# A change to a kernel

A Trainium2 kernel in Tile for eight cores. Each change is traced through the code before it is run; then its result is given, and at the end why.

## The inputs

From the reference program:

~~~python
D_MODEL = 1024
BATCH = 1
SEQ = 256
DEPTH = 2
HEAD_DIM = 64
N_HEADS = D_MODEL // HEAD_DIM
H_DIL = (N_HEADS * 3) // 8
H_FOX = (N_HEADS - H_DIL) // 2
H_SB = N_HEADS - H_DIL - H_FOX
DIL_PATTERNS = ((128, 1), (512, 4), (2048, 16))
BLOCK = 128
D_FF = ((8 * D_MODEL // 3 + 127) // 128) * 128
N_EXPERTS = 8
TOP_K = 2
N_DENSE = (DEPTH + 1) // 2
N_MOE = DEPTH // 2
PROJ_OUT = 3 * D_MODEL + H_FOX
EPS = 1e-6
NEG = -1e30
kernel_name = "hybrid_dilated_fox_stickbreaking_moe_block"
_drawn_inputs = setup_float32
def setup_float32(seed: int = 0) -> dict:
    key = jax.random.key(0)
    ks = jax.random.split(key, 16)
    f32 = jnp.float32
    sd = D_MODEL ** -0.5
    sf = D_FF ** -0.5
    return {
        "x": jax.random.normal(ks[0], (BATCH, SEQ, D_MODEL), f32),
        "mix_norm": 1.0 + 0.05 * jax.random.normal(ks[1], (DEPTH, D_MODEL), f32),
        "w_in": sd * jax.random.normal(ks[2], (DEPTH, D_MODEL, PROJ_OUT), f32),
        "forget_bias": 1.0 + 0.5 * jax.random.normal(ks[3], (DEPTH, H_FOX), f32),
        "head_norm": 1.0 + 0.05 * jax.random.normal(ks[4], (DEPTH, D_MODEL), f32),
        "w_out": sd * jax.random.normal(ks[5], (DEPTH, D_MODEL, D_MODEL), f32),
        "ffn_norm": 1.0 + 0.05 * jax.random.normal(ks[6], (DEPTH, D_MODEL), f32),
        "dense_w_gate": sd * jax.random.normal(ks[7], (N_DENSE, D_MODEL, D_FF), f32),
        "dense_w_up": sd * jax.random.normal(ks[8], (N_DENSE, D_MODEL, D_FF), f32),
        "dense_w_down": sf * jax.random.normal(ks[9], (N_DENSE, D_FF, D_MODEL), f32),
        "router_w": sd * jax.random.normal(ks[10], (N_MOE, D_MODEL, N_EXPERTS), f32),
        "moe_w_gate": sd * jax.random.normal(ks[11], (N_MOE, N_EXPERTS, D_MODEL, D_FF), f32),
        "moe_w_up": sd * jax.random.normal(ks[12], (N_MOE, N_EXPERTS, D_MODEL, D_FF), f32),
        "moe_w_down": sf * jax.random.normal(ks[13], (N_MOE, N_EXPERTS, D_FF, D_MODEL), f32),
        "final_norm": 1.0 + 0.05 * jax.random.normal(ks[14], (D_MODEL,), f32),
    }
def setup_float32(seed=0):
    import zlib
    import numpy as np
    out = dict(_drawn_inputs(seed))
    spreads = {}
    factors = {}
    for name, (base, spread) in spreads.items():
        noise = np.random.default_rng([zlib.crc32(name.encode()), seed]).standard_normal(out[name].shape)
        drawn = base * np.exp(spread * noise) if base else spread * noise
        out[name] = __import__('jax').numpy.asarray(drawn.astype(out[name].dtype))
    for name, factor in factors.items():
        out[name] = (out[name] * factor).astype(out[name].dtype)
    return out
def setup_inputs():
    return {k: jnp.asarray(v).astype(jnp.bfloat16) for k, v in setup_float32(0).items()}
~~~

## The kernel

This version passes the check below.

~~~python
import numpy as np
import ml_dtypes
import concourse.bass as bass
from concourse import mybir
BF = mybir.dt.bfloat16
F32 = mybir.dt.float32
FH = mybir.dt.float16
DI = mybir.DependencyInfo(mybir.DependencyClass.Sync, mybir.DependencyReason.DATA)
ACT = mybir.ActivationFunctionType
ALU = mybir.AluOpType
AX = mybir.AxisListType
CORES = ("core_a", "core_b", "hbm")
G8 = [list(range(8))]
EPS = 1e-6
NEG = -1e30
CAP = 128
NBLK = 22
SLOT_B = [8 + (c + 3) % 8 for c in range(8)]
def input_shard_spec():
    return {
        "w_out": (None, None, CORES),
        "dense_w_gate": (None, None, CORES),
        "dense_w_up": (None, None, CORES),
        "dense_w_down": (None, None, CORES),
        "moe_w_gate": (None, CORES, None, None),
        "moe_w_up": (None, CORES, None, None),
        "moe_w_down": (None, CORES, None, None),
    }
def _tables():
    q = np.arange(256)[:, None]
    k = np.arange(256)[None, :]
    d = q - k
    mult = ((d >= 0) & (d <= 128)).astype(np.float64)
    mult += (d >= 0) & (d % 4 == 0)
    mult += (d >= 0) & (d % 16 == 0)
    dil = np.where(mult > 0, np.log(np.maximum(mult, 1.0)), NEG).astype(np.float32)
    causal = np.where(d >= 0, 0.0, NEG).astype(np.float32)
    strict = np.where(d > 0, 0.0, NEG).astype(np.float32)
    def bf(m):
        return m.astype(ml_dtypes.bfloat16)
    masks = np.zeros((8, 128, 640), ml_dtypes.bfloat16)
    cst = np.zeros((8, 128, 32), np.float32)
    for c in range(8):
        sb = 1.0 if c < 5 else 0.0
        a = dil if c < 6 else causal
        a = np.concatenate([a[:128, :128], a[128:, :128]], axis=1)
        hi = bf(a)
        masks[c, :, 0:128] = bf((strict if c < 5 else causal)[:128, :128])
        masks[c, :, 128:384] = hi
        masks[c, :, 384:640] = bf(np.where(a > -1e29, a - hi.astype(np.float32), 0.0))
        cst[c, :, 0] = np.log(np.expm1(2.0 ** (-8.0 * (c + 1) / 6))) if c < 6 else 0.0
        cst[c, :, 1] = -1e4 if c < 5 else 0.0
        cst[c, 64:, 2] = sb * EPS ** 0.5
        cst[c, :, 3] = 1.0 - sb
        cst[c, :, 4] = -sb
        cst[c, :, 8 + c] = 1.0
        if c >= 6:
            cst[c, :, 16 + c - 6] = -1.0
        if c >= 5:
            cst[c, :, 21 + 2 + c - 5] = -1.0
    kk = np.arange(128)[:, None]
    kf = np.arange(128)[None, :]
    uu = np.zeros((128, 384), ml_dtypes.bfloat16)
    uu[:, 0:128] = np.eye(128)
    uu[:, 128:256] = kk <= kf
    uu[:, 256:384] = np.arange(1, 129)[None, :]
    return masks, cst, uu
class InOrder:
    def __init__(self, tc, eng):
        self._tc, self._eng = tc, eng
    def __getattr__(self, name):
        f = getattr(self._eng, name)
        def call(*a, **k):
            r = f(*a, **k)
            if hasattr(r, "ins"):
                self._tc.keep_in_program_order(r)
            return r
        return call
def kernel(tc, ins, outs):
    nc = tc.nc
    V, S, T, SP = (InOrder(tc, e) for e in (nc.vector, nc.scalar, nc.tensor, nc.sync))
    P = nc.gpsimd
    masks_np, cst_np, uu_np = _tables()
    masks_d = nc.inline_tensor(masks_np, name="attn_masks")
    cst_d = nc.inline_tensor(cst_np, name="core_consts")
    uu_d = nc.inline_tensor(uu_np, name="tri_consts")
    pid = nc.sync.partition_id()
    x = ins["x"]
    w_in = ins["w_in"]
    with tc.sbuf_pool(name="wt", bufs=1) as W, tc.sbuf_pool(name="act", bufs=1) as A, \
            tc.sbuf_pool(name="tmp", bufs=2) as B, tc.psum_pool(name="ps", bufs=1) as PS:
        def bank(i, shape, dtype=F32, name=None):
            return PS.tile(shape, dtype, tag=f"bank{i}", name=name or f"bank{i}")
        def after(d, anchor):
            if anchor is not None:
                tc.add_manual_dep(d.ins, anchor.ins.name, DI, reason="pace")
            return d
        xin = A.tile([128, 2, 1024], BF, name="xin", tag="g0")
        cold = W.tile([128, 256], BF, name="cold")
        V.memset(cold[:], 0.0)
        pcold = bank(7, [128, 256])
        for _ in range(10):
            T.matmul(pcold[:], cold[:, 0:128], cold[:], start=True, stop=True)
        uu = W.tile([128, 640], BF, name="uu")
        S.dma_start(out=uu[:, 0:128], in_=uu_d[:, 0:128])
        S.dma_start(out=xin[:, 1, :], in_=x[0, 128:256, :])
        wf = [W.tile([128, 8, 5], BF, name=f"wf{l}") for l in range(2)]
        S.preload_act_table_set("natural_log_exp_and_others")
        SP.dma_start(out=xin[:, 0, :], in_=x[0, 0:128, :])
        ident, U0, U1 = uu[:, 0:128], uu[:, 128:384], uu[:, 128:256]
        iota1, blk = uu[:, 384:512], uu[:, 512:640]
        onescol = uu[:, 256:257]
        offA = pid * 64
        offB = 512 + ((pid + 3) % 8) * 64
        wq, wk, wv, wo = [], [], [], []
        for l in range(2):
            wqk = W.tile([128, 2, 8, 128], BF, name=f"wqk{l}", tag=f"wqk{l}")
            wq.append(wqk[:, 0])
            wk.append(wqk[:, 1])
            wv.append(W.tile([128, 8, 128], BF, name=f"wv{l}"))
            wo.append(W.tile([128, 8, 128], BF, name=f"wo{l}"))
        cst = W.tile([128, 32], F32, name="cst")
        masks = W.tile([128, 1152], BF, name="masks")
        gv8 = W.tile([8, 128], BF, name="gv8")
        hng = W.tile([128, 2], BF, name="hng")
        def win_loads(l):
            src = w_in[l].rearrange("(k p) e -> p k e", p=128)
            return [(dst[:, :, 64 * s_:64 * s_ + 64], src[:, :, bass.ds(off + j * 1024, 64)])
                    for j, dst in ((2, wv[l]), (1, wk[l]), (0, wq[l])) for s_, off in ((0, offA), (1, offB))]
        def load_wf(l, anchor=None):
            src = w_in[l].rearrange("(k p) e -> p k e", p=128)
            after(SP.dma_start(out=wf[l][:], in_=src[:, :, 3072:3077]), anchor)
        def load_wo(l, anchor=None):
            src = ins["w_out"][l].rearrange("(h p) m -> p h m", p=64)
            after(SP.dma_start(out=wo[l][0:64, :, :], in_=src[:, 0:8, :]), anchor)
            after(SP.dma_start(out=wo[l][64:128, 0:5, :], in_=src[:, 11:16, :]), anchor)
            after(SP.dma_start(out=wo[l][64:128, 5:8, :], in_=src[:, 8:11, :]), anchor)
        SP.dma_start(out=gv8[:], in_=ins["mix_norm"][0].rearrange("(k p) -> k p", p=128))
        for n_, (o_, i_) in enumerate(win_loads(0)):
            SP.dma_start(out=o_, in_=i_)
            if n_ == 1:
                load_wf(0)
        pidg = P.partition_id()
        offAg = pidg * 64
        offBg = 512 + ((pidg + 3) % 8) * 64
        P.dma_start(out=cst[:], in_=cst_d[bass.ds(pidg, 1), :, :].rearrange("a p f -> (a p) f"))
        fb = W.tile([128, 2, 5], BF, name="fb")
        P.dma_start(out=fb[:], in_=ins["forget_bias"][:, :].partition_broadcast(128))
        msrc = masks_d[bass.ds(pid, 1), :, :].rearrange("a p f -> (a p) f")
        SP.dma_start(out=masks[:, 128:768], in_=msrc)
        SP.dma_start(out=uu[:, 128:256], in_=uu_d[:, 128:256])
        SP.dma_start(out=iota1, in_=uu_d[:, 256:384])
        gown = W.tile([128, 4], BF, name="gown")
        for l in range(2):
            P.dma_start(out=hng[0:64, l:l + 1], in_=ins["head_norm"][l, bass.ds(offAg, 64)].rearrange("(p o) -> p o", o=1))
            P.dma_start(out=hng[64:128, l:l + 1], in_=ins["head_norm"][l, bass.ds(offBg, 64)].rearrange("(p o) -> p o", o=1))
        for j, (nm, l) in enumerate((("mix_norm", 1), ("ffn_norm", 0), ("ffn_norm", 1))):
            P.dma_start(out=gown[:, j:j + 1], in_=ins[nm][l, bass.ds(pidg * 128, 128)].rearrange("(p o) -> p o", o=1))
        load_wo(0)
        wg0 = W.tile([128, 8, 352], BF, name="wg0", tag="wg0")
        wu0 = W.tile([128, 8, 352], BF, name="wu0", tag="wu0")
        wd0 = W.tile([128, 8, 3, 128], BF, name="wd0", tag="wd0")
        SP.dma_start(out=wg0[:], in_=ins["dense_w_gate"][0].rearrange("(k p) f -> p k f", p=128))
        SP.dma_start(out=wu0[:], in_=ins["dense_w_up"][0].rearrange("(k p) f -> p k f", p=128))
        dsrc = ins["dense_w_down"][0].rearrange("(c r) m -> c r m", r=352)
        SP.dma_start(out=wd0[:, :, 0:2, :], in_=dsrc[:, 0:256, :].rearrange("c (p j) m -> p c j m", j=2))
        rwb = W.tile([128, 8], BF, name="rwb")
        P.dma_start(out=rwb[:], in_=ins["router_w"][0, bass.ds(pidg * 128, 128), :])
        gfin = W.tile([128, 128], BF, name="gfin")
        P.dma_start(out=gfin[:], in_=ins["final_norm"][bass.ds(pidg * 128, 128)].partition_broadcast(128))
        wge = W.tile([128, 8, 2816], BF, name="wge")
        wue = W.tile([128, 8, 2816], BF, name="wue")
        wde_tags = [f"wde{i}" for i in range(7)] + ["wqk0", "wg0", "wu0", "wd0"]
        wde = []
        sg = ins["moe_w_gate"][0, 0].rearrange("(k p) f -> p k f", p=128)
        su = ins["moe_w_up"][0, 0].rearrange("(k p) f -> p k f", p=128)
        sd = ins["moe_w_down"][0, 0].rearrange("(b p) m -> p b m", p=128)
        chunks = []
        for g in range(6):
            f0, f1 = g * 512, min(2816, g * 512 + 512)
            for kh in range(2):
                chunks.append((wge[:, 4 * kh:4 * kh + 4, f0:f1], sg[:, 4 * kh:4 * kh + 4, f0:f1]))
            for kh in range(2):
                chunks.append((wue[:, 4 * kh:4 * kh + 4, f0:f1], su[:, 4 * kh:4 * kh + 4, f0:f1]))
            for b in range(4 * g, min(22, 4 * g + 4), 2):
                chunks.append((b, sd[:, b:b + 2, :]))
        def prefetch(n, anchor=None):
            while n > 0 and chunks:
                dst, src, *half = chunks.pop(0)
                if isinstance(dst, int):
                    wd_t = W.tile([128, 2, 1024], BF, name=f"wde_t{dst // 2}", tag=wde_tags[dst // 2])
                    wde.append(wd_t)
                    dst = wd_t[:]
                if n == 0.5 and not half:
                    m = dst.shape[1] // 2
                    chunks.insert(0, (dst[:, m:], src[:, m:], True))
                    dst, src, half = dst[:, 0:m], src[:, 0:m], [True]
                n -= 0.5 if half else 1
                after(SP.dma_start(out=dst, in_=src), anchor)
        class Exchange:
            def __init__(self, outs_, sems):
                self.cm = tc.collective(replica_groups=G8, shared_outs=[o[:] for o in outs_], sems=sems)
                self.cc, self.n, self.incs = self.cm.__enter__(), 0, []
            def gather(self, out, in_, pat, **kw):
                sem = self.cc.sems[self.n]
                self.n += 1
                k = dict(rearrange=pat) if kw.get("a2a") else dict(repeat=pat)
                inc = self.cc.remote_dma_broadcast_einops(out, in_, remote_sem=sem, **k)
                self.incs.append((sem, inc))
            def wait(self, *tiles):
                for (sem, inc), t_ in zip(self.incs, tiles):
                    self.cc.wait_inc(sem, inc, acquire=[t_[:]])
                self.incs = []
            def close(self):
                self.cm.__exit__(None, None, None)
        prefetch(1)
        ones = W.tile([128, 256], F32, name="ones")
        V.memset(ones[:], 1.0)
        V.memset(uu[:, 256:384], 1.0)
        V.memset(blk, 0.0)
        for h_ in range(2):
            V.memset(uu[64 * h_:64 * h_ + 64, 512 + 64 * h_:576 + 64 * h_], 1.0 / 64)
        V.memset(masks[:, 0:128], 0.0)
        V.memset(masks[:, 1024:1088], 1.0)
        P.tensor_scalar(masks[:, 1088:1152], ones[:, 0:64], cst[:, 3:4], None, op0=ALU.mult)
        P.tensor_scalar(masks[:, 768:896], ones[:, 0:128], cst[:, 4:5], None, op0=ALU.mult)
        P.tensor_scalar(masks[:, 896:1024], masks[:, 128:256], 0.0, None, op0=ALU.is_equal)
        P.tensor_tensor(masks[:, 896:1024], masks[:, 896:1024], ident, op=ALU.add)
        P.tensor_scalar(masks[:, 896:1024], masks[:, 896:1024], cst[:, 4:5], None, op0=ALU.mult)
        eps_t = W.tile([128, 1], F32, name="eps_t")
        V.memset(eps_t[:], EPS)
        identf = W.tile([128, 128], F32, name="identf")
        identh = W.tile([128, 128], FH, name="identh")
        g32 = W.tile([128, 8], F32, name="g32")
        gown32 = W.tile([128, 3], F32, name="gown32")
        hng32 = W.tile([128, 2], F32, name="hng32")
        wsel = [W.tile([128, 8, 2], BF, name=f"wsel{l}") for l in range(2)]
        wf_s = [W.tile([128, 8, 2], F32, name=f"wfs{l}") for l in range(2)]
        fbs = [W.tile([128, 2], F32, name=f"fbs{l}") for l in range(2)]
        def forget_cols(l):
            for j in range(2):
                sel = cst[:, 16 + 5 * j:21 + 5 * j]
                t5 = B.tile([128, 8, 5], F32, tag="t5", name="t5")
                V.tensor_tensor(t5[:], wf[l][:], sel.unsqueeze(1).to_broadcast([128, 8, 5]), op=ALU.mult)
                V.tensor_reduce(wf_s[l][:, :, j], t5[:], axis=AX.X, op=ALU.add)
                t6 = B.tile([128, 5], F32, tag="t6", name="t6")
                V.tensor_tensor(t6[:], fb[:, l, :], sel, op=ALU.mult)
                V.tensor_reduce(fbs[l][:, j:j + 1], t6[:], axis=AX.X, op=ALU.add)
            V.tensor_tensor(fbs[l][:], fbs[l][:], cst[:, 0:2], op=ALU.add)
            V.tensor_copy(wsel[l][:], wf_s[l][:])
        def warm(n, b=7, src=None):
            ps = bank(b, [128, 512])
            for _ in range(n):
                T.matmul(ps[:], ident, uu[:, 0:512] if src is None else src, start=True, stop=True)
        def rstd(out, ss, scale):
            tmp = B.tile([128, 8], F32, tag="rs", name="rs")
            n = ss.shape[-1]
            S.activation(tmp[:, 0:n], ss, ACT.Ln, bias=eps_t[:], scale=scale)
            S.activation(out, tmp[:, 0:n], ACT.Exp, scale=-0.5)
        def bcast_r(r_tok, ps, name):
            for t in range(2):
                T.matmul(ps[:, t * 128:(t + 1) * 128], r_tok[:, t:t + 1].to_broadcast([128, 128]), identf[:],
                         start=True, stop=True)
            R = A.tile([128, 256], F32, name=name, tag="R")
            V.tensor_copy(R[:], ps[:, 0:256])
            return R
        ss0 = A.tile([128, 2], F32, name="ss0")
        junk = A.tile([128, 1024], BF, name="junk", tag="k2")
        for t in range(2):
            S.activation(junk[:], xin[:, t, :], ACT.Square, accum_out=ss0[:, t:t + 1])
        r0 = A.tile([128, 2], F32, name="r0")
        rstd(r0[:], ss0[:], 1.0 / 1024)
        ghT = A.tile([128, 8, 256], FH, name="ghT0", tag="g1")
        V.tensor_copy(identf[:], ident)
        V.tensor_copy(identh[:], ident)
        pts = [bank(i, [128, 2, 256], BF) for i in range(4)]
        pgt = bank(4, [128, 8], BF)
        for t in range(2):
            for k in range(8):
                T.transpose(pts[k // 2][:, k % 2, t * 128:(t + 1) * 128], xin[:, t, k * 128:(k + 1) * 128], ident)
            if t == 0:
                T.transpose(pgt[:], gv8[:], ident[0:8, 0:8])
        V.tensor_copy(g32[:], pgt[:])
        hT = A.tile([128, 256], F32, name="hT_x", tag="hA")
        for k in range(8):
            V.tensor_scalar(ghT[:, k, :], pts[k // 2][:, k % 2, :], g32[:, k:k + 1], None, op0=ALU.mult)
        pxo = bank(5, [128, 256], BF)
        pidt = nc.tensor.partition_id()
        for t in range(2):
            T.transpose(pxo[:, t * 128:(t + 1) * 128], xin[:, t, bass.ds(pidt * 128, 128)], ident)
        S.copy(hT[:], pxo[:])
        warm(2, 7, xin[:, 1, 0:512])
        mB0, mB1 = masks[:, 128:256], masks[:, 0:128]
        mA, mL = masks[:, 256:512], masks[:, 512:768]
        def mask_t(ps, m0, m1, first):
            for b, m_ in enumerate((m0, m1, m0)):
                T.matmul(ps[:, b * 128:(b + 1) * 128], m_, ident, start=(first and b == 0), stop=False)
        def mask_z():
            zT = bank(4, [128, 384])
            mask_t(zT, mB0, mB1, True)
            return zT
        def mask_rest():
            sA, sB, zF, aT = (bank(i, [128, 384]) for i in (2, 3, 5, 6))
            for m_ in (mA, mL):
                T.matmul(sA[:, 0:256], ident, m_, start=(m_ is mA), stop=False)
                T.matmul(sA[:, 256:384], ident, m_[:, 0:128], start=False, stop=False)
            T.matmul(sB[:, 128:384], ident, masks[:, 0:256], start=True, stop=False)
            T.matmul(sB[:, 0:128], ident, mB0, start=False, stop=False)
            mask_t(zF, mB0, mB1, True)
            for m_ in (mA, mL):
                mask_t(aT, m_[:, 0:128], m_[:, 128:256], m_ is mA)
            return sA, sB, zF, aT
        def gh_bufs(name):
            return (A.tile([128, 8, 256], FH, name=f"ghT_{name}", tag=("g0" if name == "f0" else "g4")),
                    A.tile([128, 8, 2], F32, name=f"ssa_{name}"))
        def attention(l, ghT, r_tok, hcur):
            if l == 1:
                zT = mask_z()
                sA, sB, zF, aT = mask_rest()
            pv = bank(1, [128, 2, 130])
            def value_mm(ts=(0, 1)):
                for t in ts:
                    for k in range(8):
                        T.matmul(pv[:, t, 0:128], ghT[:, k, t * 128:(t + 1) * 128], wv[l][:, k, :],
                                 start=(k == 0), stop=(k == 7))
            vt = A.tile([128, 2, 128], FH, name=f"v{l}", tag="v")
            def value_out():
                for t in range(2):
                    S.mul(vt[:, t, :], pv[:, t, 0:128], r_tok[:, t:t + 1])
            if l == 0:
                forget_cols(0)
                value_mm()
                R = bcast_r(r_tok, bank(6, [128, 256]), "R0")
            y = A.tile([128, 2, 2], F32, name=f"y{l}", tag="y")
            ym = A.tile([128, 2, 2], F32, name=f"ym{l}", tag="ym")
            lf = A.tile([128, 2, 2], FH, name=f"lf{l}", tag="lf")
            def forget_mm():
                for t in range(2):
                    for k in range(8):
                        T.matmul(pv[:, t, 128:130], ghT[:, k, t * 128:(t + 1) * 128], wsel[l][:, k, :],
                                 start=(k == 0), stop=(k == 7))
            def forget_in():
                for t in range(2):
                    V.scalar_tensor_tensor(y[:, t, :], pv[:, t, 128:130], r_tok[:, t:t + 1], fbs[l][:], op0=ALU.mult, op1=ALU.add)
                V.tensor_scalar(ym[:], y[:], 40.0, None, op0=ALU.min)
            def forget_exp():
                S.activation(ym[:], ym[:], ACT.Exp)
            def forget_ln():
                S.activation(ym[:], ym[:], ACT.Ln, bias=ones[:, 0:1])
                V.tensor_tensor(lf[:], y[:], ym[:], op=ALU.max)
            if l == 1:
                forget_mm()
                forget_in()
                forget_exp()
            else:
                value_out()
            if l == 1:
                R = bcast_r(r_tok, bank(7, [128, 256]), "R1")
                forget_ln()
            pk, pq = bank(7, [128, 256]), bank(0, [128, 256])
            for ps, w in ((pk, wk[l]), (pq, wq[l]))[::1 - 2 * l]:
                for k in range(8):
                    T.matmul(ps[:], w[:, k, :], ghT[:, k, :], start=(k == 0), stop=(k == 7))
                if l == 0 and ps is pk:
                    forget_mm()
                    forget_in()
                    forget_exp()
                    forget_ln()
            if l == 0:
                zT = mask_z()
            kT = A.tile([128, 256], FH, name=f"kT{l}", tag="kT")
            qT = A.tile([128, 256], FH, name=f"qT{l}", tag="qT")
            if l == 0:
                V.tensor_tensor(kT[:], pk[:], R[:], op=ALU.mult)
            V.scalar_tensor_tensor(qT[:], pq[:], 0.125, R[:], op0=ALU.mult, op1=ALU.mult)
            if l == 1:
                V.tensor_tensor(kT[:], pk[:], R[:], op=ALU.mult)
            hA, hB = slice(0, 64), slice(64, 128)
            def q_bias(ps, s_):
                lb = [lf[:, t, s_:s_ + 1].to_broadcast([128, 128]) for t in range(2)]
                T.matmul(ps[:, 0:128], lb[0], U0[:, 0:128], start=False, stop=False)
                T.matmul(ps[:, 128:384], lb[0], U0, start=False, stop=False)
                T.matmul(ps[:, 256:384], lb[1], U1, start=False, stop=False)
            def t_bias(ps, s_):
                lb = [lf[:, t, s_:s_ + 1].to_broadcast([128, 128]) for t in range(2)]
                T.matmul(ps[:, 0:256], U1, lf[:, 0, s_:s_ + 1].to_broadcast([128, 256]), start=False, stop=False)
                T.matmul(ps[:, 256:384], U0[:, 128:256], lb[0], start=False, stop=False)
                T.matmul(ps[:, 256:384], U1, lb[1], start=False, stop=False)
            def t_scores(ps, h, last):
                T.matmul(ps[:, 0:256], kT[h, 0:128], qT[h, :], start=False, stop=False)
                T.matmul(ps[:, 256:384], kT[h, 128:256], qT[h, 128:256], start=False, stop=last)
            def q_scores(ps, h):
                T.matmul(ps[:, 128:384], qT[h, 128:256], kT[h, :], start=False, stop=False)
                T.matmul(ps[:, 0:128], qT[h, 0:128], kT[h, 0:128], start=False, stop=True)
            zc = A.tile([128, 384], F32, name=f"zc{l}", tag="f1")
            if l == 0:
                t_scores(zT, hB, True)
                sA, sB, zF, aT = mask_rest()
                S.activation(zc[:], zT[:], ACT.Abs)
            q_bias(sA, 0)
            q_bias(sB, 1)
            if l == 1:
                t_scores(zT, hB, True)
                S.activation(zc[:], zT[:], ACT.Abs)
            q_scores(sA, hA)
            q_scores(sB, hB)
            t_bias(aT, 0)
            t_scores(aT, hA, False)
            t_bias(zF, 1)
            t_scores(zF, hB, False)
            if l == 1:
                value_mm((0,))
            S.activation(zc[:], zc[:], ACT.Exp, scale=-1.0)
            S.activation(zc[:], zc[:], ACT.Ln, bias=ones[:, 0:1])
            if l == 1:
                S.mul(vt[:, 0, :], pv[:, 0, 0:128], r_tok[:, 0:1])
            nm = A.tile([128, 4], F32, name=f"nm{l}", tag="nm")
            nh = A.tile([128, 8], BF, name=f"nh{l}", tag="nh")
            def rowmax(s_, ps):
                m_ = nm[:, 2 * s_:2 * s_ + 2]
                V.tensor_reduce(m_[:, 1:2], ps[:, 128:384], axis=AX.X, op=ALU.max, negate=True)
                V.tensor_reduce(m_[:, 0:1], ps[:, 0:128], axis=AX.X, op=ALU.max, negate=True)
            def split_max():
                for s_ in range(2):
                    f_ = 1.0 if s_ == 0 else cst[:, 3:4]
                    V.tensor_scalar(nh[:, 4 * s_:4 * s_ + 2], nm[:, 2 * s_:2 * s_ + 2], f_, None, op0=ALU.mult)
                for s_ in range(2):
                    f_ = 1.0 if s_ == 0 else cst[:, 3:4]
                    V.scalar_tensor_tensor(nh[:, 4 * s_ + 2:4 * s_ + 4], nm[:, 2 * s_:2 * s_ + 2], f_,
                                           nh[:, 4 * s_:4 * s_ + 2], op0=ALU.mult, op1=ALU.subtract)
            def sub_max(s_, ps, last):
                for part in range(2):
                    n_ = [nh[:, 4 * s_ + 2 * part + t:4 * s_ + 2 * part + t + 1].to_broadcast([128, 128]) for t in range(2)]
                    for b, t in ((0, 0), (1, 1), (2, 1)):
                        T.matmul(ps[:, b * 128:(b + 1) * 128], n_[t], ident, start=False,
                                 stop=(last and part == 1 and b == 2))
            pT = [A.tile([128, 384], FH, name=f"pT{l}{s_}", tag=f"pT{s_}") for s_ in range(2)]
            sp = A.tile([128, 384], FH, name=f"sp{l}", tag="sp")
            tri, neg = masks[:, 896:1024], masks[:, 768:896]
            def softplus_out():
                V.scalar_tensor_tensor(sp[:], zT[:], 0.0, zc[:], op0=ALU.max, op1=ALU.add)
            def key_sums(last):
                T.matmul(zF[:, 128:256], neg, sp[:, 256:384], start=False, stop=False)
                T.matmul(zF[:, 0:256], tri, sp[:, 0:256], start=False, stop=False)
                T.matmul(zF[:, 256:384], tri, sp[:, 256:384], start=False, stop=last)
            if l == 0:
                softplus_out()
                key_sums(False)
            rowmax(0, sA)
            rowmax(1, sB)
            split_max()
            if l == 1:
                softplus_out()
            sub_max(0, aT, True)
            sub_max(1, zF, l == 0)
            if l == 1:
                value_mm((1,))
                key_sums(True)
                V.tensor_scalar(vt[:, 1, :], pv[:, 1, 0:128], r_tok[:, 1:2], None, op0=ALU.mult)
            S.activation(pT[0][:], aT[:], ACT.Exp)
            po, pden = bank(0, [128, 256]), bank(7, [128, 256])
            def values(s_):
                h = slice(64 * s_, 64 * s_ + 64)
                dn = masks[:, 1024 + 64 * s_:1088 + 64 * s_]
                for ps, l0, l1 in ((pden, dn, dn), (po, vt[:, 0, h], vt[:, 1, h])):
                    T.matmul(ps[h, :], l0, pT[s_][:, 0:256], start=True, stop=False)
                    T.matmul(ps[h, 128:256], l1, pT[s_][:, 256:384], start=False, stop=True)
            S.activation(pT[1][:], zF[:], ACT.Exp)
            values(0)
            values(1)
            sq = A.tile([128, 2, 256], BF, name=f"sqo{l}", tag="shsq2")
            S.activation(sq[:, 0, :], pden[:], ACT.Square, bias=cst[:, 2:3], scale=EPS ** 0.5)
            if l == 0:
                V.tensor_copy(hng32[:, 0:1], hng[:, 0:1])
            S.activation(sq[:, 1, :], po[:], ACT.Square)
            ptot = bank(1, [128, 256])
            T.matmul(ptot[:], blk, sq[:, 0, :], start=True, stop=False)
            T.matmul(ptot[:], blk, sq[:, 1, :], start=False, stop=True)
            rn = A.tile([128, 256], F32, name=f"rn{l}", tag="rn")
            S.activation(rn[:], ptot[:], ACT.Ln)
            S.activation(rn[:], rn[:], ACT.Exp, scale=-0.5)
            oT = A.tile([128, 256], FH, name=f"oT{l}", tag="oT")
            send = V.scalar_tensor_tensor(oT[:], po[:], hng32[:, l:l + 1], rn[:], op0=ALU.mult, op1=ALU.mult)
            oall = A.tile([128, 8, 256], FH, name=f"oall{l}", tag=("g2" if l == 0 else "g0"))
            if l == 0:
                nxt = gh_bufs("f0")
                ex = Exchange([oall, *nxt], 3)
            else:
                lga = A.tile([128, 8, 18], F32, name="lga")
                tka = A.tile([128, 8, 2, 128], FH, name="tka", tag="g1")
                nxt = (tka, lga)
                ex = Exchange([oall, *nxt], 3)
            ex.gather(oall[:], oT[:], "R p f -> S p R f")
            ex.wait(oall)
            warm(12)
            if l == 0:
                V.tensor_copy(gown32[:], gown[:, 0:3])
                V.tensor_copy(hng32[:, 1:2], hng[:, 1:2])
            hg = scaled(hcur, 1 if l == 0 else 2, f"a{l}")
            ph = bank(1, [128, 256])
            for c in range(8):
                T.matmul(ph[:], wo[l][:, c, :], oall[:, c, :], start=(c == 0), stop=(c == 7))
            return ph, hg, send, ex, nxt
        def scaled(hT, gcol, name):
            hg = A.tile([128, 256], F32, name=f"hg_{name}", tag="R")
            V.tensor_scalar(hg[:], hT[:], gown32[:, gcol:gcol + 1], None, op0=ALU.mult)
            return hg
        def share_h(ps, hT, hg, hnew, gcol, name, ex, bufs):
            gh = A.tile([128, 256], FH, name=f"gh_{name}", tag="sgh")
            V.scalar_tensor_tensor(gh[:], ps[:], gown32[:, gcol:gcol + 1], hg[:], op0=ALU.mult, op1=ALU.add)
            V.tensor_tensor(hnew[:], ps[:], hT[:], op=ALU.add)
            sq = A.tile([128, 256], BF, name=f"hsq_{name}", tag="shsq")
            S.activation(sq[:], hnew[:], ACT.Square)
            warm(4)
            pss = bank(0, [128, 2])
            for t in range(2):
                T.matmul(pss[:, t:t + 1], sq[:, t * 128:(t + 1) * 128], onescol, start=True, stop=True)
            ssl = A.tile([128, 2], F32, name=f"ssl_{name}")
            send = V.tensor_copy(ssl[:], pss[:])
            ghT, ssa = bufs
            ex.gather(ghT[:], gh[:], "R p f -> S p R f")
            ex.gather(ssa[:], ssl[:], "R p f -> S p R f")
            ex.wait(ghT, ssa)
            ex.close()
            ss = A.tile([128, 2], F32, name=f"ss_{name}")
            V.tensor_reduce(ss[:], ssa[:].rearrange("p r t -> p t r"), axis=AX.X, op=ALU.add)
            r = A.tile([128, 2], F32, name=f"r_{name}")
            rstd(r[:], ss[:], 1.0 / 1024)
            return ghT, r, send
        ph, hg, send, ex, nxt = attention(0, ghT, r0, hT)
        after(SP.dma_start(out=wd0[0:96, :, 2, :], in_=dsrc[:, 256:352, :].rearrange("c p m -> p c m")), send)
        load_wf(1, send)
        win1 = win_loads(1)
        for o_, i_ in win1[0:1]:
            after(SP.dma_start(out=o_, in_=i_), send)
        h1 = A.tile([128, 256], F32, name="h1", tag="hB")
        uT, r1, send = share_h(ph, hT, hg, h1, 1, "f0", ex, nxt)
        for o_, i_ in win1[1:6]:
            after(SP.dma_start(out=o_, in_=i_), send)
        prefetch(0.5, send)
        warm(5)
        S.preload_act_table_set("silu_and_others")
        hids, halls = [], []
        fcols = [slice(0, 256, 2), slice(1, 256, 2), slice(256, 352)]
        pgu = [[bank(i, [128, 256]) for i in bs] for bs in ((1, 5), (2, 0), (3, 6))]
        gss = [B.tile([128, 256], F32, name=f"gs{j}", tag=("us" if j == 2 else "gs")) for j in range(3)]
        def ffn_mm(j, i, w, ks=range(8)):
            m = (128, 128, 96)[j]
            for k in ks:
                T.matmul(pgu[j][i][0:m], w[:, k, fcols[j]], uT[:, k, :], start=(k == 0), stop=(k == 7))
        def ffn_gate(j):
            m = (128, 128, 96)[j]
            V.tensor_tensor(gss[j][0:m], pgu[j][0][0:m], R1[0:m], op=ALU.mult)
            S.activation(gss[j][0:m], gss[j][0:m], ACT.Silu)
        def ffn_hid(j):
            m = (128, 128, 96)[j]
            hid = A.tile([128, 256], FH, name=f"hid{j}", tag=f"shid{j}")
            V.tensor_tensor(gss[j][0:m], gss[j][0:m], R1[0:m], op=ALU.mult)
            hids.append(hid)
            halls.append(A.tile([128, 8, 256], FH, name=f"hall{j}", tag=f"g{j + 1}"))
            return V.tensor_tensor(hid[0:m], gss[j][0:m], pgu[j][1][0:m], op=ALU.mult)
        ffn_mm(0, 0, wg0, range(4))
        R1 = bcast_r(r1, bank(4, [128, 256]), "R_f0")
        ffn_mm(0, 0, wg0, range(4, 8))
        for j in range(3):
            if j:
                ffn_mm(j, 0, wg0)
            ffn_gate(j)
            ffn_mm(j, 1, wu0)
            send = ffn_hid(j)
        nxt = gh_bufs("m1")
        ex = Exchange([*halls, *nxt], 5)
        for j, m in enumerate((128, 128, 96)):
            ex.gather(halls[j][0:m], hids[j][0:m], "R p f -> S p R f")
        ex.wait(*halls)
        prefetch(1.5, send)
        S.preload_act_table_set("natural_log_exp_and_others")
        forget_cols(1)
        rw = W.tile([128, 8], F32, name="rw")
        V.tensor_scalar(rw[:], rwb[:], gown32[:, 2:3], None, op0=ALU.mult)
        warm(2)
        hg = scaled(h1, 0, "d")
        pd = bank(4, [128, 256])
        for j, m in enumerate((128, 128, 96)):
            for c in range(8):
                T.matmul(pd[:], wd0[0:m, c, j, :], halls[j][0:m, c, :], start=(j == 0 and c == 0), stop=(j == 2 and c == 7))
        h2 = A.tile([128, 256], F32, name="h2", tag="hA")
        uT, r2, send = share_h(pd, h1, hg, h2, 0, "m1", ex, nxt)
        load_wo(1, send)
        prefetch(6.5, send)
        ph, hg, send, ex, nxt = attention(1, uT, r2, h2)
        prefetch(2, send)
        h3 = A.tile([128, 256], F32, name="h3", tag="hB")
        gub = [bank(2 + i, [128, 4, 128]) for i in range(4)]
        for t_ in gub:
            V.memset(t_[:], 0.0)
        gh3 = A.tile([128, 256], FH, name="gh3", tag="sgh")
        V.tensor_tensor(h3[:], ph[:], h2[:], op=ALU.add)
        V.scalar_tensor_tensor(gh3[:], ph[:], gown32[:, 2:3], hg[:], op0=ALU.mult, op1=ALU.add)
        sq3 = A.tile([128, 256], BF, name="sq3", tag="shsq")
        S.activation(sq3[:], h3[:], ACT.Square)
        plg = bank(0, [128, 2, 9])
        ptk = bank(7, [128, 2, 128], FH)
        tok = A.tile([128, 2, 128], FH, name="tok", tag="shid2")
        for t in range(2):
            T.matmul(plg[:, t, 0:8], h3[:, t * 128:(t + 1) * 128], rw[:], start=True, stop=True)
        for t in range(2):
            T.matmul(plg[:, t, 8:9], sq3[:, t * 128:(t + 1) * 128], onescol, start=True, stop=True)
        for t in range(2):
            T.transpose(ptk[:, t, :], gh3[:, t * 128:(t + 1) * 128], identh[:])
        lgl = A.tile([128, 18], F32, name="lgl")
        V.tensor_copy(lgl[:], plg[:].rearrange("p t e -> p (t e)"))
        send = V.tensor_copy(tok[:], ptk[:])
        tka, lga = nxt
        ex.gather(lga[:], lgl[:], "R p f -> S p R f")
        ex.gather(tka[:], tok[:], "R p t f -> S p R t f")
        ex.wait(lga, tka)
        ex.close()
        prefetch(100, send)
        warm(5)
        lgs = A.tile([128, 2, 9], F32, name="lgs")
        V.tensor_reduce(lgs[:].rearrange("p t e -> p (t e)"), lga[:].rearrange("p r x -> p x r"), axis=AX.X, op=ALU.add)
        r3 = A.tile([128, 2], F32, name="r3")
        rstd(r3[:], lgs[:, :, 8], 1.0 / 1024)
        top = A.tile([128, 2, 8], F32, name="top")
        lsel = A.tile([128, 2, 8], F32, name="lsel")
        lo = A.tile([128, 2], F32, name="lo")
        V.tensor_tensor(lsel[:], lgs[:, :, 0:8], cst[:, 8:16].unsqueeze(1).to_broadcast([128, 2, 8]), op=ALU.mult)
        V.max(top[:, 0, :], lgs[:, 0, 0:8])
        V.tensor_reduce(lo[:], lsel[:], axis=AX.X, op=ALU.add)
        V.max(top[:, 1, :], lgs[:, 1, 0:8])
        msk = A.tile([128, 2], BF, name="msk")
        V.tensor_tensor(msk[:], lo[:], top[:, :, 1], op=ALU.is_ge)
        mskb = msk
        ppos = bank(1, [128, 2])
        T.matmul(ppos[:, 0:1], U0[:, 0:128], mskb[:, 0:1], start=True, stop=True)
        T.matmul(ppos[:, 1:2], U0[:, 128:256], mskb[:, 0:1], start=True, stop=False)
        T.matmul(ppos[:, 1:2], U1, mskb[:, 1:2], start=False, stop=True)
        pcnt = bank(0, [1, 1])
        for t in range(2):
            T.matmul(pcnt[:], mskb[:, t:t + 1], onescol, start=(t == 0), stop=(t == 1))
        pm = A.tile([128, 2], F32, name="pm")
        dd = A.tile([128, 2, 2], F32, name="dd")
        V.tensor_tensor(dd[:, :, 0], top[:, :, 1], top[:, :, 0], op=ALU.subtract)
        V.tensor_tensor(dd[:, :, 1], lo[:], top[:, :, 0], op=ALU.subtract)
        V.tensor_tensor(dd[:], dd[:], r3[:].unsqueeze(2).to_broadcast([128, 2, 2]), op=ALU.mult)
        S.activation(dd[:], dd[:], ACT.Exp)
        cov = A.tile([1, 1], F32, name="cov")
        cnt = A.tile([1, 3], mybir.dt.int32, name="cnt")
        S.preload_act_table_set("silu_and_others")
        V.tensor_tensor(pm[:], ppos[:], msk[:], op=ALU.mult)
        oh = A.tile([128, 2, CAP], FH, name="oh", tag="shsq")
        og = A.tile([128, 2, CAP], FH, name="og", tag="shid0")
        def one_hots(dst, pos, val):
            for t in range(2):
                V.tensor_scalar(dst[:, t, :], iota1[:, 0:CAP], pos[:, t:t + 1], val[:, t:t + 1], op0=ALU.is_equal, op1=ALU.mult)
        one_hots(oh, pm, r3)
        V.tensor_scalar(cnt[:, 1:2], pcnt[:], 1.0, float(CAP), op0=ALU.max, op1=ALU.min)
        V.tensor_copy(cnt[:, 0:1], pcnt[:])
        V.tensor_scalar(cov[:], pcnt[:], -float(CAP), 512.0, op0=ALU.add, op1=ALU.mult)
        V.tensor_scalar(cnt[:, 2:3], cov[:], 1.0, 512.0, op0=ALU.max, op1=ALU.min)
        ug = A.tile([128, 8, CAP], BF, name="ug", tag="k2")
        def gather_tokens(pugs, sel, ug):
            for qd in range(4):
                pug = pugs[qd]
                for kk in range(2):
                    for t in range(2):
                        T.matmul(pug[:, kk, 0:CAP], tka[:, 2 * qd + kk, t, :], sel[:, t, :], start=(t == 0), stop=(t == 1))
                (V.tensor_copy if qd % 2 == 0 else S.copy)(ug[:, 2 * qd:2 * qd + 2, :], pug[:, 0:2, 0:CAP])
        def gates(dst):
            V.tensor_scalar(dst[:], dd[:, :, 0], 1.0, None, op0=ALU.add)
            V.reciprocal(dst[:], dst[:])
            V.tensor_tensor(dst[:], dst[:], dd[:, :, 1], op=ALU.mult)
        sgs = [B.tile([128, 4, CAP], FH, tag="sgt", name=f"sgt{i}") for i in range(2)]
        hds = [B.tile([128, 4, CAP], FH, tag="hd", name=f"hd{i}") for i in range(2)]
        def load_count(i, engines, lo, hi):
            loads, vals = nc.values_load_multi_w_load_instructions(
                cnt[:, i:i + 1], engines=engines, min_val=lo, max_val=hi,
                skip_runtime_bounds_check_because="a count of the 256 tokens, or clamped")
            for ld in loads:
                tc.keep_in_program_order(ld)
            return vals[0]
        def proj(g, w, ps, ncol=None):
            for b in range(min(NBLK, 4 * g + 4) - 4 * g):
                f0 = (4 * g + b) * 128
                for k in range(8):
                    o_, i_ = ps[:, b, 0:CAP], ug[:, k, :]
                    if ncol is not None:
                        o_, i_ = o_.shape_from_register(ncol), i_.shape_from_register(ncol)
                    T.matmul(o_, w[:, k, f0:f0 + 128], i_, start=(k == 0), stop=(k == 7))
        def silu(g):
            nb = min(NBLK, 4 * g + 4) - 4 * g
            S.activation(sgs[g % 2][:, 0:nb, :], gub[2 * (g % 2)][:, 0:nb, 0:CAP], ACT.Silu)
        def gated(g):
            nb = min(NBLK, 4 * g + 4) - 4 * g
            V.tensor_tensor(hds[g % 2][:, 0:nb, :], sgs[g % 2][:, 0:nb, :], gub[1 + 2 * (g % 2)][:, 0:nb, 0:CAP], op=ALU.mult)
        def down_mm(py, b, hf, hd=None):
            hd = hds[b // 4 % 2] if hd is None else hd
            w = wde[b // 2][:, b % 2, :].rearrange("p (k h f) -> p h k f", h=2, f=64)[:, hf]
            T.matmul(py[hf][0:CAP].rearrange("p (k f) -> p k f", f=64), hd[:, b % 4, :], w,
                     start=(b == 0), stop=(b == NBLK - 1))
        def down(py, g):
            for b in range(4 * g, min(NBLK, 4 * g + 4)):
                for hf in range(2):
                    down_mm(py, b, hf)
        gather_tokens([bank(i, [128, 2, CAP]) for i in (1, 0, 6, 7)], oh, ug)
        ncol, nov = nc.tensor.shape_register(0), nc.tensor.shape_register(1)
        T.move_shape([ncol], [((1, load_count(1, [mybir.EngineType.PE], 1, CAP)),)])
        gate = A.tile([128, 2], F32, name="gate")
        gates(gate)
        one_hots(og, pm, gate)
        ogT = A.tile([128, 2, 128], FH, name="ogT", tag="shid1")
        py = [bank(6, [128, 512]), bank(7, [128, 512])]
        pog = bank(0, [128, 2, 128], FH)
        yov = [A.tile([128, 512], BF, name=f"yov{hf}", tag=("hA" if hf == 0 else "R")) for hf in range(2)]
        ogT2 = A.tile([128, 2, 128], BF, name="ogT2")
        for t_ in (*yov, ogT2):
            P.memset(t_[:], 0.0)
        pos2 = A.tile([128, 2], F32, name="pos2")
        gate2 = A.tile([128, 2], F32, name="gate2")
        sel2 = A.tile([128, 2, CAP], FH, name="sel2", tag="shid2")
        ug2 = A.tile([128, 8, CAP], BF, name="ug2", tag="g4")
        hid2 = [A.tile([128, w], FH, name=f"hid2{i}", tag=f"g{2 + i}") for i, w in enumerate((2048, 768))]
        n_all = load_count(0, mybir.ALL_ENGINES, 0, 256)
        flat = [t_[0:CAP].rearrange("p s f -> p (s f)") for t_ in gub]
        def second_hidden():
            V.tensor_scalar(pos2[:], pm[:], -float(CAP), None, op0=ALU.add)
            one_hots(sel2, pos2, r3)
            gather_tokens(gub, sel2, ug2)
            for c in range(6):
                f0 = c * 512
                n = min(512, 2816 - f0)
                hid = hid2[c // 4][0:CAP, f0 % 2048:f0 % 2048 + n]
                pg, pu = flat[2 * (c % 2)][:, 0:n], flat[1 + 2 * (c % 2)][:, 0:n]
                for w, ps in ((wge, pg), (wue, pu)):
                    for k in range(8):
                        T.matmul(ps, ug2[:, k, :], w[:, k, f0:f0 + n], start=(k == 0), stop=(k == 7))
                S.activation(hid, pg, ACT.Silu)
                V.tensor_tensor(hid, hid, pu, op=ALU.mult)
        def second_down(pyo):
            gates(gate2)
            one_hots(sel2, pos2, gate2)
            for g in range(6):
                bs = range(4 * g, min(NBLK, 4 * g + 4))
                for b in bs:
                    T.matmul(gub[g % 2][:, b % 4, 0:CAP], hid2[b // 16][0:CAP, b % 16 * 128:b % 16 * 128 + 128],
                             identh[0:CAP, 0:CAP], start=(b % 4 == 0), stop=(b == bs[-1]))
                V.tensor_copy(sgs[g % 2][:, 0:len(bs), :], gub[g % 2][:, 0:len(bs), 0:CAP])
                for b in bs:
                    for hf in range(2):
                        down_mm(pyo, b, hf, sgs[g % 2])
            for hf in range(2):
                S.copy(yov[hf][0:CAP], pyo[hf][0:CAP])
            for t in range(2):
                T.matmul(gub[2][0:CAP, t, :], sel2[:, t, :], identh[:], start=(t == 0), stop=(t == 1))
            V.tensor_copy(ogT2[0:CAP], gub[2][0:CAP, 0:2, :])
        for g in range(6):
            proj(g, wge, gub[2 * (g % 2)], ncol)
            silu(g)
            if g == 5:
                S.preload_act_table_set("natural_log_exp_and_others")
                for b in range(16, 20):
                    down_mm(py, b, 0)
            proj(g, wue, gub[1 + 2 * (g % 2)], ncol)
            gated(g)
            if g == 0:
                for t in range(2):
                    T.transpose(pog[0:CAP, t, :], og[:, t, :], identh[:])
                V.tensor_copy(ogT[0:CAP], pog[0:CAP])
                T.move_shape([nov], [((1, load_count(2, [mybir.EngineType.PE], 1, 512)),)])
            if 0 < g < 5:
                down(py, g - 1)
            if g == 1:
                with tc.If(n_all > CAP):
                    second_hidden()
            if g == 2:
                pyo = [bank(hf, [128, 512]) for hf in range(2)]
                with tc.If(n_all > CAP):
                    second_down(pyo)
        fin_ss = A.tile([128, 2, 2], F32, name="fin_ss")
        gfv = gfin[:].rearrange("p (h f) -> p h f", h=2)
        ybs = [A.tile([128, 512], FH, name=f"yb{hf}", tag=("k2" if hf == 0 else "shsq2")) for hf in range(2)]
        yps = [A.tile([128, 8, 2, 64], FH, name=f"yp{hf}", tag=("g0" if hf == 0 else "g4")) for hf in range(2)]
        yrs = [A.tile([128, 8, 2, 64], FH, name=f"yr{hf}", tag=("g1" if hf == 0 else "f1")) for hf in range(2)]
        for b in range(16, 20):
            down_mm(py, b, 1)
        for hf in range(2):
            for b in range(20, NBLK):
                down_mm(py, b, hf)
            S.copy(ybs[hf][0:CAP], py[hf][0:CAP])
        for hf in range(2):
            for t in range(2):
                pc = gub[2 * t + hf][:].rearrange("p s f -> p (s f)")
                T.matmul(pc, ogT[0:CAP, t, :], ybs[hf][0:CAP], start=True, stop=False)
                T.matmul(pc.shape_from_register(nov), ogT2[:, t, :], yov[hf][:].shape_from_register(nov), start=False, stop=True)
                (V.tensor_copy if t == 0 else S.copy)(yps[hf][:, :, t, :], pc.rearrange("p (s f) -> p s f", f=64))
        pf = [bank(hf, [128, 2, 64]) for hf in range(2)]
        for hf in range(2):
            for t in range(2):
                T.matmul(pf[hf][:, t, :], h3[:, t * 128:(t + 1) * 128], identf[:, hf * 64:hf * 64 + 64],
                         start=(t == 0), stop=False)
        fall = [A.tile([128, 8, 2, 64], FH, name=f"fall{hf}", tag=f"g{2 + hf}") for hf in range(2)]
        fsa = A.tile([128, 8, 4], F32, name="fsa")
        ex = Exchange([*yrs, *fall, fsa], 5)
        for hf in range(2):
            ex.gather(yrs[hf][:], yps[hf][:], "R p S t f -> S p R t f", a2a=True)
        ex.wait(*yrs)
        warm(2, 6)
        fins = []
        for hf in range(2):
            for rr in range(8):
                T.matmul(pf[hf][:], identh[:], yrs[hf][:, rr], start=False, stop=(rr == 7))
            jk = A.tile([128, 2, 64], F32, name=f"jk{hf}", tag="sp")
            fin = A.tile([128, 2, 64], FH, name=f"fin{hf}", tag=f"pT{hf}")
            if hf == 0:
                V.tensor_tensor(fin[:], pf[hf][:], gfv[:, hf].unsqueeze(1).to_broadcast([128, 2, 64]), op=ALU.mult)
            for t in range(2):
                S.activation(jk[:, t, :], pf[hf][:, t, :], ACT.Square, accum_out=fin_ss[:, hf, t:t + 1])
            if hf == 1:
                V.tensor_tensor(fin[:], pf[hf][:], gfv[:, hf].unsqueeze(1).to_broadcast([128, 2, 64]), op=ALU.mult)
            fins.append(fin)
        ex.gather(fall[0][:], fins[0][:], "R p t f -> S p R t f")
        ex.gather(fsa[:], fin_ss[:].rearrange("p h t -> p (h t)"), "R p f -> S p R f")
        ex.gather(fall[1][:], fins[1][:], "R p t f -> S p R t f")
        ex.wait(fall[0], fsa, fall[1])
        ex.close()
        fss = A.tile([128, 2], F32, name="fss")
        V.tensor_reduce(fss[:], fsa[:].rearrange("p r (h t) -> p t r h", h=2), axis=AX.XY, op=ALU.add)
        rf = A.tile([128, 2], F32, name="rf")
        rstd(rf[:], fss[:], 1.0 / 1024)
        ot = A.tile([128, 2, 8, 2, 64], BF, name="ot", tag="g1")
        for hf, t in ((0, 0), (1, 0), (0, 1), (1, 1)):
            src, dst = fall[hf][:, :, t, :], ot[:, t, :, hf, :]
            if (hf, t) == (1, 1):
                S.mul(dst, src, rf[:, t:t + 1])
            else:
                V.tensor_scalar(dst, src, rf[:, t:t + 1], None, op0=ALU.mult)
        for t in range(2):
            (SP, S)[t].dma_start(out=outs[0][0, t * 128:(t + 1) * 128, :], in_=ot[:, t].rearrange("p r h f -> p (r h f)"))
~~~

## The check

Each version is built for the chip and then run in the instruction-level simulator with its race detector on. The run must end, and the outputs must be finite and agree with the reference within bounds. A version can fail by a data race, a semaphore race, a deadlock, NaN or inf, wrong values, a read of memory that it has not written, or a refusal by the build. The simulator fills memory that was never written with NaN and refuses most reads of bytes that still belong to an earlier tile. Tile gives a tile its slot at its first write; tiles of one tag take their slots in the order in which the code first writes them, while other ready work may be reordered; a deadlock over slots is found when the kernel is built.

## Change 1, to the kernel above

~~~diff
--- before.py
+++ after.py
@@ -131,10 +131,10 @@
             src = w_in[l].rearrange("(k p) e -> p k e", p=128)
             after(SP.dma_start(out=wf[l][:], in_=src[:, :, 3072:3077]), anchor)
         def load_wo(l, anchor=None):
-            src = ins["w_out"][l].rearrange("(h p) m -> p h m", p=64)
-            after(SP.dma_start(out=wo[l][0:64, :, :], in_=src[:, 0:8, :]), anchor)
-            after(SP.dma_start(out=wo[l][64:128, 0:5, :], in_=src[:, 11:16, :]), anchor)
-            after(SP.dma_start(out=wo[l][64:128, 5:8, :], in_=src[:, 8:11, :]), anchor)
+            src = ins["w_out"][l].rearrange("(h i j) m -> h i (j m)", i=8, j=8)
+            dst = wo[l].rearrange("(c s i) j m -> s c i (j m)", c=8, s=2)
+            for s_, c0, c1, h0 in ((0, 0, 8, 0), (1, 0, 5, 11), (1, 5, 8, 8)):
+                after(SP.dma_start(out=dst[s_, c0:c1], in_=src[h0:h0 + c1 - c0]), anchor)
         SP.dma_start(out=gv8[:], in_=ins["mix_norm"][0].rearrange("(k p) -> k p", p=128))
         for n_, (o_, i_) in enumerate(win_loads(0)):
             SP.dma_start(out=o_, in_=i_)
@@ -204,7 +204,8 @@
             def gather(self, out, in_, pat, **kw):
                 sem = self.cc.sems[self.n]
                 self.n += 1
-                k = dict(rearrange=pat) if kw.get("a2a") else dict(repeat=pat)
+                k = dict(rearrange=pat) if kw.pop("a2a", False) else dict(repeat=pat)
+                k.update(kw)
                 inc = self.cc.remote_dma_broadcast_einops(out, in_, remote_sem=sem, **k)
                 self.incs.append((sem, inc))
             def wait(self, *tiles):
@@ -213,7 +214,7 @@
                 self.incs = []
             def close(self):
                 self.cm.__exit__(None, None, None)
-        prefetch(1)
+        prefetch(2)
         ones = W.tile([128, 256], F32, name="ones")
         V.memset(ones[:], 1.0)
         V.memset(uu[:, 256:384], 1.0)
@@ -357,21 +358,20 @@
             if l == 1:
                 R = bcast_r(r_tok, bank(7, [128, 256]), "R1")
                 forget_ln()
+            kT = A.tile([128, 256], FH, name=f"kT{l}", tag="kT")
+            qT = A.tile([128, 256], FH, name=f"qT{l}", tag="qT")
             pk, pq = bank(7, [128, 256]), bank(0, [128, 256])
             for ps, w in ((pk, wk[l]), (pq, wq[l]))[::1 - 2 * l]:
                 for k in range(8):
                     T.matmul(ps[:], w[:, k, :], ghT[:, k, :], start=(k == 0), stop=(k == 7))
                 if l == 0 and ps is pk:
+                    V.tensor_tensor(kT[:], pk[:], R[:], op=ALU.mult)
                     forget_mm()
                     forget_in()
                     forget_exp()
                     forget_ln()
             if l == 0:
                 zT = mask_z()
-            kT = A.tile([128, 256], FH, name=f"kT{l}", tag="kT")
-            qT = A.tile([128, 256], FH, name=f"qT{l}", tag="qT")
-            if l == 0:
-                V.tensor_tensor(kT[:], pk[:], R[:], op=ALU.mult)
             V.scalar_tensor_tensor(qT[:], pq[:], 0.125, R[:], op0=ALU.mult, op1=ALU.mult)
             if l == 1:
                 V.tensor_tensor(kT[:], pk[:], R[:], op=ALU.mult)
@@ -490,7 +490,7 @@
                 tka = A.tile([128, 8, 2, 128], FH, name="tka", tag="g1")
                 nxt = (tka, lga)
                 ex = Exchange([oall, *nxt], 3)
-            ex.gather(oall[:], oT[:], "R p f -> S p R f")
+            ex.gather(oall[:], oT[:], "R (a j) f -> S (R a) j f", sizes={"j": 8})
             ex.wait(oall)
             warm(12)
             if l == 0:
@@ -587,7 +587,7 @@
         h2 = A.tile([128, 256], F32, name="h2", tag="hA")
         uT, r2, send = share_h(pd, h1, hg, h2, 0, "m1", ex, nxt)
         load_wo(1, send)
-        prefetch(6.5, send)
+        prefetch(7, send)
         ph, hg, send, ex, nxt = attention(1, uT, r2, h2)
         prefetch(2, send)
         h3 = A.tile([128, 256], F32, name="h3", tag="hB")
~~~

### Trace

1. The hunks, in order.
 - `load_wo`: three DMAs per layer into `wo0`/`wo1` with a new row layout, both sides rearranged.
 - `gather`: pops `a2a` and forwards the remaining keywords to the einops call.
 - `prefetch(1)` becomes `prefetch(2)`: `wge` bytes and the SP queue.
 - `attention`: the `kT`/`qT` tile() calls move up; for l=0 the `kT` write moves ahead of the forget matmuls. Banks 7, 0 and 1; tags `kT`, `qT`.
 - `ex.gather(oall...)`: new pattern with `sizes={"j": 8}`; `oall` keeps [128, 8, 256] and its semaphore.
 - `prefetch(6.5)` becomes `prefetch(7)`: `wge`, `wue`, `wde_t*`.

2. `load_wo`, source side. The shard of `w_out[l]` is [1024, 128]. `"(h i j) m -> h i (j m)", i=8, j=8` gives h=16, i=8 and a run of 8*128 = 1024 contiguous elements. Row index is 64h + 8i + j. The triples are (s=0, c 0..7, h 0..7), (s=1, c 0..4, h 11..15) and (s=1, c 5..7, h 8..10). Shapes are [8,8,1024], [5,8,1024] and [3,8,1024] on both sides, so counts agree: 8+8 = 16 heads.

3. `load_wo`, destination coverage. `"(c s i) j m -> s c i (j m)"` puts c, s, i at partition 16c + 8s + i. For s=0, c=0 it is 0..7; c=7 gives 112..119. For s=1, c=0 gives 8..15; c=5 gives 88..95; c=7 gives 120..127. All 128 partitions are written once, each with 1024 bf16, which fills the [8,128] row. No byte of `wo[l]` is left unwritten if the access pattern is taken as written.

4. Is that destination legal? Its dims are [16 rows, c], [1 row, 8], [1, 1024]. The second dim steps a whole partition, and c and i cannot merge because of the 8-partition gap that s leaves. The Trainium skill's DMA page, in its rules for kernel authors, states that an SBUF-side DMA pattern whose non-leading dim steps whole partitions builds and runs, yet on the chip later steps stay inside the partition of dim 0. Taken literally, only partitions 16c + 8s would get the right data. This is a real hazard on silicon. Whether the lowering splits such a pattern into separate transfers, or the simulator follows the tensor view, lies in lines not printed. The rule also says that building does not refuse it. The suspicion stays open as the main risk.

5. The gather layout. `oT` is [128, 256] with p = 64s + d. `(a j)` with j=8 gives a=16, p = 8a + j. Output `(R a) j f` has 8*16 = 128 partitions, 8 slots and 256 columns, the shape of `oall`. Source rank R lands on partitions 16R..16R+15: rank 0 on 0..15, rank 5 on 80..95, rank 7 on 112..127. These are disjoint, so no two ranks write one byte, and each destination run is j*f = 2048 fp16 elements. The source partitions (a j) remain 128 consecutive rows in one step, so the source can be expressed with its partition dim leading; the destination has only `a` over partitions.

6. Do the two layouts agree in the contraction? `T.matmul(ph[:], wo[l][:, c, :], oall[:, c, :])` now lets its index mean j. At index j and partition 16R + a, `oall` holds row 8a + j of rank R. With a = 8s + i that is row 64s + 8i + j. `wo` at the same place holds head(R, s), row 8i + j.
 For s=0 the head is R, matching `offA = pid * 64`. For s=1 it is 8 + (R+3)%8: rank 0 is 11, rank 4 is 15, rank 5 is 8, matching `offB`. Sample: R=5, a=9, j=3 is `oT` row 75, head 8 row 11; `wo` partition 89 is c=5, s=1, i=1, j=3, head 8 row 11. The sum covers the same 1024 terms in a new order.

7. Keyword handling. For `a2a=True`, pop removes it, so `k` is `rearrange=pat` alone. Ordinary gathers have an empty `kw`. Only the `oall` call adds `sizes`. The callee's signature is not printed. The semaphore index still comes from `self.n`, so layer 0 uses semaphores 0, 1, 2 of 3 and `ex.wait(oall)` still acquires that same tile. No new increment shares a wait.

8. Early `kT` at l=0. `R = bcast_r(r_tok, bank(6...), "R0")` precedes it, and `pk` has received its stop at k=7 before `V.tensor_tensor(kT[:], pk[:], R[:])`. The vector op has one PSUM input and the other in SBUF. The next TensorE work, `forget_mm`, writes bank 1, and `pq` is bank 0, so neither shares bank 7. Vector order becomes kT, forget_in, the `lf` max, then qT; nothing in that list waits for something behind it. At l=1 the kT write stays after qT, and the tags have one tile per layer, so moving the tile() call does not alter slot order.

9. Prefetch counting. Per g the list is 2 `wge`, 2 `wue`, 2 `wde`. `prefetch(2)` takes chunks 0, 1. `prefetch(0.5)` splits chunk 2. `prefetch(1.5)` takes its other half, then chunk 3, ending at n=0. `prefetch(7)` takes 4 to 10, with `wde0`, `wde1`, `wde2`. `prefetch(2)` takes 11 (`wde3`) and 12. `prefetch(100)` drains the rest. Tags `wde0`..`wde6` belong to nobody else; `wqk0`, `wg0`, `wu0`, `wd0` begin at pair 7, still drained after the dense FFN. No slot cycle appears, and no pool grows.

10. Ordering of the `wo` loads. The tile is still written and read under its own name, with the DMA and matmul dependencies generated by the framework. Layer 1's load carries `send` and touches a separate tile, so no earlier reader is disturbed.

11. Weighing. Layout algebra, semaphores, banks and slots all close. The riskiest new access is `dst[s_, c0:c1]` of step 4; its coverage closes through the `(c s i)` indexing of step 3 under the tensor view. Should the same-partition reading be modelled, rows of `wo` would be unwritten and the first matmul over them would read uninitialised bytes. The printed lines give no refusal, so a pass is the forecast, with that reservation.

Verdict before the run: it passes the check (chance of passing: 66 in 100).

### Result

The version read memory that it had not written, or went out of bounds.

~~~text
concourse.bass_interp.WorkerFailure: Worker process crashed during simulation: 1 (exit code 1), 2 (exit code 1), 3 (exit code 1), 4 (exit code 1), 5 (exit code 1), 6 (exit code 1), 7 (exit code 1), 8 (exit code 1)
Worker 1 raised ValueError: wo0_131: access pattern [[16384, 8], [1, 8192]] at element offset 0, with 2-byte elements, spans bytes [0, 16384) of each partition, counted from the tensor's first byte there, but the tensor's bytes there are [0, 2048). On trn2 a run past the end does not wrap into the next partition: it lands on whatever is allocated after the tensor in the same one. Keep the access inside the tensor, or allocate one tensor that covers the whole range
(The other workers' errors are in this exception's `raised`, and on stderr.)
~~~

## Trying a fix

Step 4 found it. For `wo0`, `dst[0, 0:8]` steps 16 rows (16384 elements), but `i` and `(j m)` fold into `[1, 8192]`: 16384 bytes against a 2048-byte row. Each (c, s) block needs its own DMA, whose leading dim steps one row across eight partitions.

~~~diff
--- before.py
+++ after.py
@@ -132,8 +132,9 @@
             after(SP.dma_start(out=wf[l][:], in_=src[:, :, 3072:3077]), anchor)
         def load_wo(l, anchor=None):
-            src = ins["w_out"][l].rearrange("(h i j) m -> h i (j m)", i=8, j=8)
-            dst = wo[l].rearrange("(c s i) j m -> s c i (j m)", c=8, s=2)
-            for s_, c0, c1, h0 in ((0, 0, 8, 0), (1, 0, 5, 11), (1, 5, 8, 8)):
-                after(SP.dma_start(out=dst[s_, c0:c1], in_=src[h0:h0 + c1 - c0]), anchor)
+            src = ins["w_out"][l].rearrange("(h i j) m -> h i j m", i=8, j=8)
+            for c in range(8):
+                for s_, h in ((0, c), (1, SLOT_B[c])):
+                    p0 = 16 * c + 8 * s_
+                    after(SP.dma_start(out=wo[l][p0:p0 + 8, :, :], in_=src[h]), anchor)
         SP.dma_start(out=gv8[:], in_=ins["mix_norm"][0].rearrange("(k p) -> k p", p=128))
         for n_, (o_, i_) in enumerate(win_loads(0)):
~~~

Sixteen DMAs per layer write partitions 16c + 8s to 16c + 8s + 7, so all 128 rows are filled, each block with head c or `SLOT_B[c]`, as step 6 needs. No tile grows; the DMA count rises from 3 to 16 per layer. The main risk is the `oall` gather, whose source splits partitions into `(a j)`: if its lowering keeps j as a later dim, the same fault appears there. Chance of passing: 64 in 100.

The patched version passed the check.

The run bears out the cause: with each (c, s) block in a DMA of its own, the access stays inside the row. The patch cures the fault and keeps the change's layout; it gives up the three-DMA form, sixteen per layer now. The `oall` gather that the forecast named as the main risk passed as written, in the simulator only, since the patched version was not run on a chip. No run tested the other hunks alone.

## Why change 1 failed

The deciding rule is in the message and in the Trainium skill's DMA page: partitions come from dim 0 alone, and a run past the row end stays in that partition. Before the change, slices such as `wo[l][0:64, :, :]` left p as the one partition dim, and the later dims stayed inside one row. On trn2 the kernel would go wrong too: by that page such a DMA runs and writes its data over unrelated SBUF bytes.

The trace in hindsight. Step 4 found the hazard and cited the rule, then set it aside with "Whether the lowering splits such a pattern into separate transfers" and called the deciding lines unprinted. The steps and counts of the pattern follow from printed lines. It checked that c and i do not merge, not that i merges with (j m). The rule it cited says such a pattern mis-addresses, which already spoke against a pass.

Step 3's coverage of "All 128 partitions" holds only in the flat view, and step 11 used it to close the access. Step 11 also guessed a later matmul reading unwritten rows; the message refuses the DMA access itself. The layout algebra of step 6 recounts correctly, and the patched version passed with that layout. So do the chunks that step 9 gives to each `prefetch` call. Step 9's "Per g the list is 2 `wge`, 2 `wue`, 2 `wde`" is wrong for g=5, which has one `wde` chunk (b=20); nothing in the result turns on it.

To carry over. When a DMA's SBUF side is rearranged so that the partition axis splits into several dims, write out the steps and counts, with the dims after the first that form one uniform step merged: if a dim after the first still steps whole rows (a destination walked through a shape register is exempt), or a merged run is longer than the row, the access runs past the end of the row in the same partition, so do not rely on flat-view coverage.
